# A change to a kernel

A Trainium2 kernel in Tile. Each change is traced through the code before it is run; then its result is given, and at the end why.

## The inputs

From the reference program:

~~~python
D_MODEL = 1024
BATCH = 1
SEQ = 256
DEPTH = 2
GRID_W = 64
CTX_LEN = 256
N_MIXERS = 2
N_MOD = 6
NORM_EPS = 1e-6
POS_BASE = 10000.0
RNN_WIDTH = 1280
RNN_HEADS = 5
RNN_BLOCK = RNN_WIDTH // RNN_HEADS
CONV_WIDTH = 4
CONV_PAD_LEFT = 2
CONV_PAD_RIGHT = CONV_WIDTH - 1 - CONV_PAD_LEFT
LRU_C = 8.0
LAMBDA_MIN = 0.9
LAMBDA_MAX = 0.999
SGU_WIDTH = 2048
SGU_HEADS = 8
SGU_GROUP = SGU_WIDTH // SGU_HEADS
CHUNK = 128
N_EXPERTS = 64
TOP_K = 8
N_GROUPS = 8
TOPK_GROUPS = 4
EXPERTS_PER_GROUP = N_EXPERTS // N_GROUPS
EXPERT_FF = 256
SHARED_FF = 256
ROUTED_SCALE = 2.5
MOE_BLOCK = 128
kernel_name = 'hybrid_rglru_sgu_moe_dit'
_first_inputs = setup_inputs
_narrow_inputs = setup_inputs
~~~

The reference program's inputs, by name, type and shape:

~~~text
x: float32 [1, 256, 1024]
c: float32 [1, 1024]
ctx: float32 [1, 256, 1024]
c_ctx: float32 [1024]
ada_w: float32 [2, 1024, 6144]
ada_b: float32 [2, 6144]
mix_norm_g: float32 [2, 1024]
ffn_norm_g: float32 [2, 1024]
a_w_in: float32 [1, 1024, 2560]
a_conv_w: float32 [1, 4, 1280]
a_conv_b: float32 [1, 1280]
a_gate_r_w: float32 [1, 2, 5, 256, 256]
a_gate_r_b: float32 [1, 2, 1280]
a_gate_i_w: float32 [1, 2, 5, 256, 256]
a_gate_i_b: float32 [1, 2, 1280]
a_lambda: float32 [1, 2, 1280]
a_w_out: float32 [1, 1280, 1024]
b_w_in: float32 [1, 1024, 4096]
b_ln_g: float32 [1, 2048]
b_ln_b: float32 [1, 2048]
b_w_s: float32 [1, 8, 128, 128]
b_b_s: float32 [1, 8, 128]
b_w_out: float32 [1, 2048, 1024]
router_w: float32 [2, 1024, 64]
router_b: float32 [2, 64]
moe_w_gu: float32 [2, 64, 1024, 512]
moe_w_down: float32 [2, 64, 256, 1024]
shared_w_gu: float32 [2, 1024, 512]
shared_w_down: float32 [2, 256, 1024]
final_norm_g: float32 [1024]
~~~

## The kernel

This version passes the check below. Parts that the changes do not touch are left out, as marked.

~~~python
from collections import deque
from contextlib import ExitStack
import numpy as np
import concourse.bass as bass
import concourse.tile as tile
from concourse import mybir
from concourse.bass import ds
F32 = mybir.dt.float32
F32R = mybir.dt.float32r
BF = mybir.dt.bfloat16
I32 = mybir.dt.int32
AF = mybir.ActivationFunctionType
OP = mybir.AluOpType
P = 128
D = 1024
KD = 8
T = 256
# ... lines 18 to 35 left out
def make_plan():
    by = {}
    for r, u in enumerate(UNITS):
        by.setdefault(u, []).append(r)
    order = list(range(TOP))
    groups = []
    for kind in BATCHES:
        units = []
        for u in KINDS[kind]:
            r = by[u].pop(0)
            order.append(r)
# ... lines 47 to 54 left out
def spans(units):
    out = []
    i = 0
    while i < 4:
# ... lines 59 to 61 left out
        out.append((units[i][0], units[i][1], 32 * i, 32 * n))
        i += n
    return out
def runs(units):
    wide = spans(units)
    w = 128
    while any(n % w or o % w for _, _, o, n in wide):
# ... lines 69 to 72 left out
def batch_tiles():
    seen, out = set(), []
    for b in range(NG // 2):
        new = []
        for g in GROUPS[2 * b:2 * b + 2]:
            n = []
            for q, _ in g:
                if q not in seen:
                    seen.add(q)
                    n.append(q)
            new.append(n)
        top = [TOP_AT[b]] if b in TOP_AT else []
        if b == NG // 2 - 1:
            assert not top
            out.append([(p, q) for n in new for p in range(3) for q in n])
            continue
        out.append([(p, q) for n in (new[0], top, new[1]) for p in range(2) for q in n]
# ... lines 90 to 93 left out
def make_consts():
    parts = []
    def put(name, a):
        o = sum(p.shape[1] for p in parts)
        COLS[name] = (o, a.shape[1])
        parts.append(np.ascontiguousarray(a, dtype=np.float32))
    i = np.arange(P)
    put("ident", np.eye(P))
# ... lines 102 to 128 left out
    both = [e.reshape(-1, 4, P).transpose(2, 1, 0).reshape(P, -1) for e in (er, ec)]
    return np.ascontiguousarray(np.concatenate(both, axis=1).astype(np.float32))
def prep(i):
# ... lines 132 to 171 left out
    o["m_dn"] = g["moe_w_down"].reshape(128, 2, P, 2, 512).transpose(0, 2, 3, 1, 4).reshape(128, P, 2048)
    o["s_gu"] = g["shared_w_gu"].reshape(2, 2, 4, P, 512).transpose(0, 1, 3, 2, 4).reshape(2, 2, P, 2048)
    o["s_dn"] = g["shared_w_down"].reshape(2, 2, P, 2, 512).transpose(0, 2, 3, 1, 4).reshape(2, P, 2048)
    o = {k: np.ascontiguousarray(v) for k, v in o.items()}
# ... lines 176 to 183 stand in the diff
        self.loads, self.tiles, self.where = [], [], []
        self.slots = deque()
        self.freed, self.taken = set(), 0
        self.ready = {None}
        self.now, self.dma, self.due, self.since = 0.0, 0.0, [], {}
    def arrival(self, n):
        self.pump()
        return self.due[n] if n < len(self.due) else 1e9
    def grow(self, pool, name, n):
        self.slots.extend((pool, f"{name}{i}") for i in range(n))
        self.pump()
    def add(self, name, fn, need=None):
        self.loads.append((name, fn, need))
    def pump(self):
        while len(self.tiles) < len(self.loads) and self.slots:
            name, fn, need = self.loads[len(self.tiles)]
            if need not in self.ready:
                break
            w = self.slots.popleft()
            t = w[0].tile([P, 2048], F32, name=w[1])
            self.where.append(w)
            self.tiles.append(t)
            self.dma = max(self.dma, self.since.get(w, 0.0)) + LOAD
            self.due.append(self.dma + LATE)
            fn(t)
# ... lines 209 to 213 left out
    def tile(self, n):
        self.pump()
        assert n < len(self.tiles), (n, self.loads[n][0])
        return self.tiles[n]
    def free(self, n):
        self.freed.add(n)
        self.since[self.where[n]] = self.now
        self.slots.append(self.where[n])
# ... lines 222 to 232 left out
def _body(nc, tc, a, pp, rp, ps, ps1, dr):
    V, S, G, PE = nc.vector, nc.scalar, nc.gpsimd, nc.tensor
    st = Stream(nc)
    def mm(out, lhsT, rhs, start, stop):
        PE.matmul(out, lhsT, rhs, start=start, stop=stop, skip_group_check=True)
    def mm3(out, wh, wl, xh, xl, start, stop):
        mm(out, wh, xh, start, False)
        mm(out, wh, xl, False, False)
        mm(out, wl, xh, False, stop)
    def bank(shape=(P, 512)):
        return ps.tile(list(shape), F32, name="b")
    def bcast_row(src, n, off=0):
        return bass.AP(tensor=src.tensor, offset=src.offset + off, ap=[[0, P], [1, n]])
    def w(name, ap, need=None, parts=None):
        def fn(t):
            if parts is None:
# ... lines 249 to 253 left out
        st.add(name, fn, need)
# ... lines 255 to 262 left out
    for h in range(5):
        for e in [x for p in zip("ACB", FILL[h]) for x in p]:
            if isinstance(e, str):
                plan0.append((e, h))
# ... lines 267 to 271 left out
    for kind, i in plan0[1:]:
        if kind == "A":
            w("a_in", a["a_in"][5 + i])
        elif kind == "B":
            w("gate", None, parts=[a["a_gr"][i], a["a_gi"][i]])
# ... lines 277 to 286 left out
    def moe_loads(l):
        tiles = [x for b in BATCH_TILES for x in b]
        for i, (part, q) in enumerate(tiles):
            halves = [slice(0, 1024), slice(1024, 2048)] if i >= len(tiles) - SPLIT else [slice(0, 2048)]
            def fn(t, q=q, part=part, l=l, halves=halves):
# ... lines 292 to 301 left out
            st.add(f"m{part}", fn, ("order", l))
# ... lines 303 to 337 left out
    C = {k: cst[:, o:o + n] for k, (o, n) in COLS.items()}
    ident = C["ident"]
# ... lines 340 to 348 left out
    for v in range(2):
        S.activation(out=stat[:, :, v], in_=ccs[:, v, :], func=AF.Silu)
# ... lines 351 to 364 left out
        S.activation(out=warm_t, in_=onesf[:, 0:1], func=func)
    ada_ps = {}
    def ada_mm(n, k, p):
        t = st.tile(n)
        for j in range(4):
            mm(p[32 * j:32 * j + 32, :], stat[:, k, :], t[:, 512 * j:512 * (j + 1)], k == 0, k == 7)
        st.free(n)
    def ada_done(l, c, p, tmp, name, bufs):
        r = tmp.tile([P, 512], F32, name=name, bufs=bufs)
        V.transpose(out=r, in_=p)
        r = r.rearrange("p (b r) -> p b r", b=16)
        V.tensor_tensor(out=mod[:, l, 2 * c:2 * c + 2, :], in0=r[:, :, 0].rearrange("p (v k) -> p v k", v=2),
                        in1=adab[:, l, 2 * c:2 * c + 2, :], op=OP.add)
    def ada_half(n, i, p):
        t = st.tile(n)
        for k in range(2):
            for j in range(4):
                mm(p[32 * j:32 * j + 32, :256], stat[:, 2 * i + k, :], t[:, 1024 * k + 256 * j:1024 * k + 256 * j + 256], i + k == 0, i + k == 4)
        st.free(n)
    def ada_quarter(n, i, p):
        t = st.tile(n)
        for k in range(4):
            for j in range(4):
                mm(p[32 * j:32 * j + 32, :P], stat[:, 4 * i + k, :], t[:, 512 * k + P * j:512 * k + P * j + P], i + k == 0, i + k == 4)
        st.free(n)
    def ada_quarter_done(b, p, tmp):
        r = tmp.tile([P, 512], F32, name="hf", bufs=4)[:, :P]
        V.transpose(out=r, in_=p[:, :P])
        r = r.rearrange("p (v k r) -> p v k r", v=2, k=2)
        ks = slice(2 * b, 2 * b + 2)
        for x, to in ((0, mod[:, 0, 0:2, ks]), (1, modc[:, :, ks])):
            V.tensor_tensor(out=to, in0=r[:, :, :, x], in1=adab[:, 0, 0:2, ks], op=OP.add)
    def ada_half_done(v, p, tmp, name, bufs):
        r = tmp.tile([P, 512], F32, name=name, bufs=bufs)[:, :256]
        V.transpose(out=r, in_=p[:, :256])
        V.tensor_tensor(out=mod[:, 1, v, :], in0=r.rearrange("p (b r) -> p b r", b=8)[:, :, 0], in1=adab[:, 1, v, :], op=OP.add)
    def ada_step(l, c, k, tmp):
        if k == 0:
            ada_ps[l, c] = bank() if (l, c) == (1, 1) else ps1.tile([P, 512], F32, name="s")
        ada_mm(st.reserve("ada"), k, ada_ps[l, c])
        if k == 7:
            ada_done(l, c, ada_ps[l, c], tmp, "hf", 4)
    def scale_of(out, sc, g):
        V.scalar_tensor_tensor(out=out, in0=sc, scalar=1.0, in1=g, op0=OP.add, op1=OP.mult)
    def rsqrt(m, n):
# ... lines 410 to 412 left out
        V.tensor_scalar(out=q.bitcast(I32), in0=m.bitcast(I32), scalar1=1, scalar2=None, op0=OP.logical_shift_right)
        V.tensor_scalar(out=h, in0=m, scalar1=-0.5, scalar2=None, op0=OP.mult)
        V.tensor_scalar(out=y.bitcast(I32), in0=q.bitcast(I32), scalar1=-1, scalar2=0x5F3759DF, op0=OP.mult, op1=OP.add)
        cols = [slice(i, i + 1) for i in range(n)]
        for _ in range(3):
# ... lines 418 to 424 left out
        V.reciprocal(out=q, in_=m)
        S.activation(out=y, in_=q, func=AF.Sqrt)
        V.scalar_tensor_tensor(out=m, in0=m, scalar=-0.5, in1=y, op0=OP.mult, op1=OP.mult)
        V.tensor_tensor(out=m, in0=m, in1=y, op=OP.mult)
        V.scalar_tensor_tensor(out=y, in0=m, scalar=1.5, in1=y, op0=OP.add, op1=OP.mult)
    def rstd_of(p, n, out, dg=None):
        m = pp.tile([P, n], F32, name=f"rs_m{n}")
        V.tensor_scalar(out=m, in0=p, scalar1=1.0 / D, scalar2=EPS, op0=OP.mult, op1=OP.add)
        y = pp.tile([P, n], F32, name=f"rq_y{n}")
        root(m, y, n)
        dg = rs_d if dg is None else dg
        nd = dg.shape[1]
        def spread():
            for i in range(n):
                V.tensor_scalar(out=dg[:, i % nd, :], in0=ident, scalar1=y[:, i:i + 1], scalar2=None, op0=OP.mult)
                mm(out[:, i * P:(i + 1) * P], onesf, dg[:, i % nd, :], i == 0, True)
        return y, spread
    def splitter(tmp, tiles, eng, bufs=4):
        out = []
        def get(q, last=None):
            while len(out) < min(q + 3, last or 4 * len(tiles)):
                i, c = divmod(len(out), 4)
                t = st.tile(tiles[i])[:, 512 * c:512 * c + 512]
                hi = tmp.tile([P, 512], F32R, name="wh", bufs=bufs)
                lo = tmp.tile([P, 512], F32R, name="wl", bufs=bufs)
                S.copy(out=hi, in_=t)
                eng(i, c).tensor_tensor(out=lo, in0=t, in1=hi.bitcast(F32), op=OP.subtract)
                out.append((hi, lo))
# ... lines 453 to 456 left out
    def cut(parts, c):
        return [x[:, c * P:c * P + P] for x in parts]
    class Tail:
        def __init__(self, tmp, l, gain, rw, name, bufs, per=2, some=6):
            self.per, self.some = per, some
            self.tmp, self.l, self.gain, self.router = tmp, l, gain, rw is not None
# ... lines 463 to 470 left out
            if rw is not None:
# ... lines 472 to 474 left out
                V.tensor_tensor(out=rws, in0=rw, in1=s2.unsqueeze(2).to_broadcast([P, 8, 64]), op=OP.mult)
                for k in range(8):
                    self._mm(self.sh, mod[:, l, 3, k:k + 1].to_broadcast([P, P]), rw[:, k, :], k == 7)
        def _mm(self, out, lhsT, rhs, stop):
            mm(out, lhsT, rhs, self.first, stop)
# ... lines 480 to 510 left out
    def mixer0(rx):
      with tc.tile_pool(name="m0", bufs=1) as mp, tc.tile_pool(name="m0t", bufs=2) as tp:
# ... lines 513 to 524 left out
        pe = tp.tile([P, 272], F32, name="T", bufs=2)
# ... lines 526 to 537 left out
        for half, e in ((0, pe[:, :16].rearrange("p (k r) -> p k r", k=4).unsqueeze(3).to_broadcast([P, 4, 4, 64])),
                        (1, pe[:, 16:].rearrange("p (k c) -> p k c", k=4).unsqueeze(2).to_broadcast([P, 4, 4, 64]))):
# ... lines 540 to 544 left out
        for half in range(2):
# ... lines 546 to 556 left out
        _, spread = rstd_of(p[:, 0:4], 4, rsb, tp.tile([P, 4, P], F32, name="hf", bufs=4))
# ... lines 558 to 574 left out
        wq = splitter(tp, [2] + [base + i for i in users[1:]], split_eng)
# ... lines 576 to 594 left out
                f = tp.tile([P, 2, T], F32, name="hf", bufs=4)
# ... lines 596 to 656 left out
        def B(h, q):
            warm(AF.Exp)
            uc, us = ucs.pop(h)
            y = ys[h] = tp.tile([P, 2, T], F32, name="hf", bufs=4)
            for jt in range(2):
                ft = 2 * h + jt
                ta, te, ti = (tp.tile([P, 2, 512], F32, name=n, bufs=2) for n in ("T", "Tt", "I"))
                for g in range(2):
                    for d in range(2):
                        p = bank()
                        for k in range(2):
                            mm3(p, *cut(wq(q + 2 * jt + g), 2 * d + k), us[:, 0, k, :], us[:, 1, k, :], k == 0, k == 1)
                        S.activation(out=(ta, ti)[g][:, d, :], in_=p, func=AF.Tanh, scale=0.5, bias=(rb_, ib_)[g][:, d, ft:ft + 1])
                if jt:
                    wq(q + 5)
# ... lines 672 to 675 left out
                uv = uc[:, jt].rearrange("p s t -> p (s t)").unsqueeze(1).to_broadcast([P, 2, 512])
                V.scalar_tensor_tensor(out=te, in0=ta, scalar=1.0, in1=te, op0=OP.add, op1=OP.mult)
                V.tensor_scalar(out=ta, in0=te, scalar1=-1.0, scalar2=1.0, op0=OP.mult, op1=OP.add)
                V.scalar_tensor_tensor(out=te, in0=te, scalar=2.0, in1=te, op0=OP.subtract, op1=OP.mult)
                V.scalar_tensor_tensor(out=ti, in0=ti, scalar=1.0, in1=uv, op0=OP.add, op1=OP.mult)
                held.append((h, jt, y, ta, te, ti))
        def B_end(h, jt, y, ta, te, ti):
# ... lines 683 to 695 left out
            if jt:
                if h < 4:
                    done.append(h)
                else:
                    gated(h)
        def Cg(i, q):
            p = bank()
            for j in range(2):
                for k in range(8):
                    mm3(p[:, j * T:(j + 1) * T], *cut(wq(q + 2 * j + k // 4), k % 4), h0(0, k)[:, :T], h0(1, k)[:, :T], k == 0, k == 7)
            gs[i] = tp.tile([P, 2, T], F32, name="hf", bufs=4)
            S.activation(out=gs[i].rearrange("p f t -> p (f t)"), in_=p, func=AF.Gelu_apprx_tanh)
        ob = {}
        def release():
            if held:
                B_end(*held.popleft())
        def gated(h):
            yv, gv = ys.pop(h), gs.pop(h)
            hi, lo = (z[:, 2 * h:2 * h + 2, :] for z in (zh, zl))
            V.tensor_tensor(out=yv, in0=yv, in1=gv, op=OP.mult)
            (G if h < 4 else V).tensor_copy(out=hi, in_=yv)
            (G if h < 4 else V).tensor_tensor(out=lo, in0=yv, in1=hi.bitcast(F32), op=OP.subtract)
        def O(i, q):
            ob[i] = bank()
            if i == 0:
                release()
            for j in range(2):
                for f in range(8):
                    mm3(ob[i][:, j * T:(j + 1) * T], *cut(wq(q + 2 * j + f // 4), f % 4), zh[:, f, :], zl[:, f, :],
# ... lines 725 to 727 left out
        def Q(_, q):
            wq(q + 1)
            for i in range(4):
                for j in range(2):
                    for f in range(2):
                        mm3(ob[i][:, j * T:(j + 1) * T], *cut(wq(q + 2 * f + i // 2), 2 * i % 4 + j), zh[:, 8 + f, :], zl[:, 8 + f, :],
# ... lines 734 to 738 left out
        for i, (kind, j) in enumerate(plan0):
            if kind == "F":
                l, c, k = fillers[j]
                ada_step(l, c, k, tp)
                wq(4 * sum(u < i for u in users) + 1)
                continue
            if kind == "O" and j == 0:
                tail = Tail(tp, 0, mod[:, 0, 2, :], rw, "hf", 4)
# ... lines 747 to 755 left out
            n = st.reserve({"A": "a_in", "C": "a_in", "B": "gate", "O": "a_out", "Q": "a_out"}[kind])
            deque({"A": A, "B": B, "C": Cg, "O": O, "Q": Q}[kind](j, 4 * users.index(n - base)) or (), 0)
            if kind == "C":
# ... lines 759 to 761 left out
                if j == 3:
                    V.tensor_copy(out=identb, in_=ident)
# ... lines 764 to 769 left out
    def mixer1(tail):
      rsb = bank()
      _, spread = rstd_of(tail.ss, 2, rsb)
      warm(AF.Gelu_apprx_tanh)
      ada_p = bank()
      ada = [st.reserve("ada") for _ in range(4)]
      ada_half(ada[0], 0, ada_p)
      spread()
      for i in range(1, 4):
          ada_half(ada[i], i, ada_p)
      with tc.tile_pool(name="m1", bufs=1) as mp, tc.tile_pool(name="m1t", bufs=2) as tp:
        h1 = mp.tile([P, 2, 8, T], F32R, name="h1")
        s_ = mp.tile([P, 8], F32, name="s_")
        v = [mp.tile([P, 2, 512], F32, name="v", bufs=5) for _ in range(4)]
# ... lines 784 to 786 left out
        def low(k):
            V.scalar_tensor_tensor(out=h1[:, 1, k, :], in0=f[:, k, :], scalar=mod[:, 1, 0, k:k + 1],
                                   in1=h1[:, 0, k, :].bitcast(F32), op0=OP.add, op1=OP.subtract)
# ... lines 790 to 792 left out
        wq = splitter(tp, list(range(base, base + 24)), lambda i, c: G if i in (0, 8) else V)
        for k in range(8):
# ... lines 795 to 798 left out
            if 0 < k < 5:
                wq(k - 3)
        low(7)
        ada_half_done(4, ada_p, tp, "z", 4)
# ... lines 803 to 810 left out
        def proj(c, dst, after):
            pb = [bank(), bank()]
            for k in range(8):
                wts = wq(8 * c + k)
                for tt in range(2):
                    mm3(pb[tt], *(h1[:, x, k, tt * P:(tt + 1) * P] for x in range(2)), *wts, k == 0, k == 7)
            for tt in range(2):
                o = dst(c % 4, tt)
                S.activation(out=o, in_=pb[tt], func=AF.Gelu_apprx_tanh)
                after(tt, c % 4, o)
        rv = []
        def stats():
# ... lines 823 to 825 left out
            rv.append(rsqrt(vr, 2))
        rows = {}
        def ln_rows(c):
            rows[c] = [tp.tile([P, 512], F32, name="z", bufs=4) for _ in range(2)]
            for t, n in zip(rows[c], ("b_lg", "b_lb")):
                S.dma_start(t, bcast_row(a[n], 512, 512 * c))
        def ln_chunk(c):
            lg, lb = rows.pop(c)
            for tt in range(2):
                o = v[c][:, tt, :]
                V.tensor_scalar(out=o, in0=o, scalar1=mv[:, tt, 0:1], scalar2=rv[0][:, tt:tt + 1], op0=OP.subtract, op1=OP.mult)
                G.tensor_tensor(out=o, in0=o, in1=lg, op=OP.mult)
                G.tensor_tensor(out=o, in0=o, in1=lb, op=OP.add)
# ... lines 839 to 844 left out
        def proj_u(c):
            pb = [bank(), bank()]
            for k in range(8):
# ... lines 848 to 854 left out
                if (c, k) in GATE_AT:
                    b = GATE_AT.index((c, k))
                    gt.append(spatial(b))
                    if b < c:
                        gate(b)
# ... lines 860 to 862 left out
                wts = wq(8 * (4 + c) + k)
                for i in range(4):
                    mm3(pb[i // 2][:, T * (i % 2):T * (i % 2) + T], *cut(wts, i), h1[:, 0, k, :], h1[:, 1, k, :],
                        k == 0 and i % 2 == 0, k == 7)
            return pb
        def gelu(c, i, p):
            S.activation(out=u[:, 4 * c + 2 * i:4 * c + 2 * i + 2, :].rearrange("p f t -> p (f t)"), in_=p, func=AF.Gelu_apprx_tanh)
        def spatial(c):
            t = mp.tile([P, 4, T], F32, name="v", bufs=5)
            for i in range(2):
                p = bank()
                for j in range(2):
                    for tt in range(2):
                        mm(p[:, T * j + P * tt:T * j + P * tt + P], v[c][:, tt, P * (2 * i + j):P * (2 * i + j) + P], ws[:, 2 * c + i, :],
                           j == 0 and tt == 0, True)
                V.tensor_tensor(out=t[:, 2 * i:2 * i + 2, :].rearrange("p f (n q) -> p (f n) q", q=P),
                                in0=p.rearrange("p (n q) -> p n q", q=P),
                                in1=bs[:, 2 * c + i, :].unsqueeze(1).to_broadcast([P, 4, P]), op=OP.add)
            return t
        def gate(c):
            for i in range(2):
                t = gt[c][:, 2 * i:2 * i + 2, :]
                V.tensor_tensor(out=t, in0=t, in1=u[:, 4 * c + 2 * i:4 * c + 2 * i + 2, :], op=OP.mult)
        def split(c, i):
            if c not in zl:
                zl[c] = mp.tile([P, 4, T], F32R, name="v", bufs=5)
            t = gt[c][:, 2 * i:2 * i + 2, :]
            hi = zh(c)[:, 2 * i:2 * i + 2, :]
            S.copy(out=hi, in_=t)
            (G if c > 1 and i else V).tensor_tensor(out=zl[c][:, 2 * i:2 * i + 2, :], in0=t, in1=hi.bitcast(F32), op=OP.subtract)
        gt, zl, zs = [], {}, []
        def zh(c):
            if len(zs) <= min(c, 1):
                zs.append(mp.tile([P, 12 if c else 4, T], F32R, name="h1" if c else "z0"))
            return zs[0] if c == 0 else zs[1][:, 4 * c - 4:4 * c, :]
        for c in range(4):
            pu = proj_u(c)
            if c < 3:
                for i in range(2):
                    gelu(c, i, pu[i])
                if c < len(gt):
                    gate(c)
# ... lines 905 to 908 left out
        gate(3)
        wq(64)
        for c in range(2, 4):
            for i in range(2):
                split(c, i)
            wq(63 + c)
        tl = Tail(tp, 1, mod[:, 1, 2, :], rw, "z", 4)
        for dt in range(8):
            p = bank()
            for f in range(16):
                mm3(p[:, :T], *cut(wq(64 + 4 * dt + f // 4), f % 4), zh(f // 4)[:, f % 4, :], zl[f // 4][:, f % 4, :], f == 0, f == 15)
# ... lines 920 to 925 left out
    def moe(l, tail):
      rsb = bank()
      with tc.tile_pool(name=f"e{l}", bufs=1) as mp, tc.tile_pool(name=f"e{l}t", bufs=2) as tp:
# ... lines 929 to 931 left out
        def into_x(d, y):
            V.scalar_tensor_tensor(out=xT[:, d, :], in0=y, scalar=mod[:, l, 5, d:d + 1], in1=xT[:, d, :], op0=OP.mult, op1=OP.add)
        ups = deque()
# ... lines 935 to 943 stand in the diff
            while ups:
# ... lines 945 to 997 stand in the diff
        sgu = [st.reserve("s_gu") for _ in range(2)]
        if l == 0:
            ada = {k: st.reserve("ada") for k in range(LATE_FILL, 8)}
            ada_p = ada_ps[1, 1]
            for k in range(LATE_FILL, 8):
                ada_mm(ada[k], k, ada_p)
        else:
            ada = [st.reserve("ada") for _ in range(4)]
            ada_p = bank()
            for i in range(2):
                ada_half(ada[i], i, ada_p)
# ... lines 1009 to 1019 stand in the diff
        warm(AF.Silu)
        sc = mp.tile([P, 2, 64], F32, name="sc")
        for tt in range(2):
            V.scalar_tensor_tensor(out=sc[:, tt, :], in0=tail.rt[:, tt, :], scalar=rstd[:, tt:tt + 1], in1=tail.csh, op0=OP.mult, op1=OP.add)
        S.activation(out=sc, in_=sc, func=AF.Tanh, scale=0.5)
        spread()
# ... lines 1026 to 1032 stand in the diff
            G.tensor_tensor(out=hT[:, k, :], in0=xT[:, k, :], in1=rsc, op=OP.mult)
            S.activation(out=hT[:, k, :], in_=hT[:, k, :], func=AF.Identity, scale=s2[:, k:k + 1], bias=mod[:, l, 3, k:k + 1])
            S.copy(out=hh[:, k, :], in_=hT[:, k, :])
        def h_low(k):
            (G if k < 3 else V).tensor_tensor(out=hl[:, k, :], in0=hT[:, k, :], in1=hh[:, k, :].bitcast(F32), op=OP.subtract)
        for k in range(4):
            h_part(k)
            if k:
                h_low(k - 1)
        for k in range(4, 6):
            h_part(k)
        sel = mp.tile([P, 2, 64], F32, name="sel")
        V.scalar_tensor_tensor(out=sel, in0=sc, scalar=0.5, in1=rb[:, l, :].unsqueeze(1).to_broadcast([P, 2, 64]), op0=OP.mult, op1=OP.add)
        gm = mp.tile([P, 2, 8, 8], F32, name="gm")
        for tt in range(2):
            for g in range(8):
                V.max(out=gm[:, tt, g, :], in_=sel[:, tt, 8 * g:8 * g + 8])
        gs = mp.tile([P, 2, 8], F32, name="gs")
        V.tensor_tensor(out=gs, in0=gm[:, :, :, 0], in1=gm[:, :, :, 1], op=OP.add)
        m8 = mp.tile([P, 2, 8], F32, name="m8")
        for tt in range(2):
# ... lines 1054 to 1058 left out
        V.tensor_scalar(out=kp, in0=kp, scalar1=-2e38, scalar2=-1e30, op0=OP.is_gt, op1=OP.mult)
        selv = sel.rearrange("p t (g e) -> p (t g) e", g=8)
        V.tensor_tensor(out=selv, in0=selv, in1=kp.rearrange("p t g -> p (t g)").unsqueeze(2).to_broadcast([P, 16, 8]), op=OP.add)
        m8b = mp.tile([P, 2, 8], F32, name="m8b")
        mk = mp.tile([P, 2, 64], F32, name="mk")
        for tt in range(2):
            V.max(out=m8b[:, tt, :], in_=sel[:, tt, :])
            V.match_replace(out=mk[:, tt, :], in_to_replace=m8b[:, tt, :], in_values=sel[:, tt, :], imm_value=-3e38)
        V.tensor_scalar(out=mk, in0=mk, scalar1=-2e38, scalar2=None, op0=OP.is_le)
        mb = mp.tile([P, 2, 2, 64], BF, name="mb")
        V.tensor_copy(out=mb, in_=mk.unsqueeze(2).to_broadcast([P, 2, 2, 64]))
        if l == 0:
            ada_done(1, 1, ada_p, tp, "hf", 2)
        pc = bank()
        pos = pc[:, 0:128].rearrange("p (t e) -> p t e", t=2)
        nrow, ncol = pc[:, 128:192], pc[:, 192:193]
        for tt in range(2):
            mm(ncol, mb[:, tt].rearrange("p c e -> p (c e)"), onesb[:, 0:1], tt == 0, tt == 1)
        for tt in range(2):
            mm(nrow, onesb, mb[:, tt, 0, :], False, tt == 1)
# ... lines 1079 to 1085 stand in the diff
        V.tensor_scalar(out=kc, in0=ncol, scalar1=64.0, scalar2=C["kcol"], op0=OP.mult, op1=OP.add)
        kr = mp.tile([P, 64], F32, name="kr")
        V.scalar_tensor_tensor(out=kr, in0=nrow, scalar=64.0, in1=C["krow"], op0=OP.mult, op1=OP.add)
        junk = rs_d[:, 0, :]
        rank = mp.tile([P, 1], F32, name="rank")
        V.scalar_tensor_tensor(out=junk[:, :64], in0=kr, scalar=kc, in1=onesf[:, :64], op0=OP.is_gt, op1=OP.mult, accum_out=rank)
        pb = mp.tile([P, 128], F32, name="pb")
        V.scalar_tensor_tensor(out=pb, in0=C["rk"], scalar=rank, in1=C["blk"], op0=OP.is_equal, op1=OP.mult)
        po = bank()
        mm(po[0:1, 0:64], C["ecol"][0:64, :], pb[0:64, 0:64], True, True)
        order = mp.tile([1, 64], I32, name="order")
        V.tensor_scalar(out=order, in0=po[0:1, 0:64], scalar1=float(64 * l), scalar2=None, op0=OP.add)
        orders[l] = order
        st.ready.add(("order", l))
        st.now = st.dma = max(st.now, st.dma)
        st.pump()
        V.tensor_scalar(out=sc, in0=sc, scalar1=0.5, scalar2=0.5, op0=OP.mult, op1=OP.add)
        V.tensor_copy(out=nc_, in_=ncol)
        V.scalar_tensor_tensor(out=ag[:, :, 0:64], in0=pos, scalar=1.0, in1=mk, op0=OP.add, op1=OP.mult)
        for tt in range(2):
            V.scalar_tensor_tensor(out=ag[:, tt, 64:], in0=sc[:, tt, :], scalar=1.0, in1=mk[:, tt, :],
                                   op0=OP.mult, op1=OP.mult, accum_out=gsum[:, tt:tt + 1])
        V.reciprocal(out=gsum, in_=gsum)
        for tt in range(2):
            V.tensor_scalar(out=ag[:, tt, 64:], in0=ag[:, tt, 64:], scalar1=gsum[:, tt:tt + 1], scalar2=2.5, op0=OP.mult, op1=OP.mult)
        pt = bank()
        for tt in range(2):
            PE.transpose(pt[:, tt * P:(tt + 1) * P], ag[:, tt, :], ident)
        agt.append(mp.tile([P, T], F32, name="agt"))
        V.tensor_copy(out=agt[0], in_=pt[:, :T])
        for k in range(6, 8):
            h_part(k)
        for k in range(3, 8):
            h_low(k)
        up(2)
        if l:
            ada_half_done(5, ada_p, tp, "hf", 2)
        cape = mp.tile([P, 1], F32, name="cape")
        V.scalar_tensor_tensor(out=junk[:, :64], in0=pb[:, :64], scalar=1.0, in1=C["cap"], op0=OP.mult, op1=OP.mult, accum_out=cape)
        over = mp.tile([P, 1], F32, name="over")
        V.tensor_tensor(out=over, in0=nc_, in1=cape, op=OP.is_gt)
        up(0)
        p1, p2 = bank(), bank()
        mm(p1[:, :T], pb, agt[0], True, True)
        aqt = mp.tile([P, T], BF, name="aqt")
        V.tensor_copy(out=aqt, in_=p1[:, :T])
        for tt in range(2):
            mm(p2[:, tt * P:(tt + 1) * P], agt[0][:, tt * P:(tt + 1) * P], pb, tt == 0, True)
        agq = mp.tile([P, 2, 128], F32, name="agq")
        V.tensor_copy(out=agq, in_=p2[:, :T].rearrange("p (t q) -> p t q", t=2))
        up(4)
        pf = bank()
        mm(pf[0:1, 0:1], over[0:64, :], onesf[0:64, 0:1], True, True)
        flag = mp.tile([1, 1], I32, name="flag")
        V.tensor_copy(out=flag, in_=pf[0:1, 0:1])
        def overflow():
            fv = nc.values_load(flag[0:1, 0:1], min_val=0, max_val=64)
            with tc.If(fv > 0):
                pg = bank()
                mm(pg[0:64, :T], ident[:, 64:128], agt[0], True, True)
                lgt = tp.tile([P, T], F32, name="h", bufs=2)
                V.tensor_scalar(out=lgt[0:64, :], in0=agt[0][0:64, :], scalar1=cape[0:64, :], scalar2=None, op0=OP.is_gt)
                V.tensor_tensor(out=lgt[0:64, :], in0=lgt[0:64, :], in1=pg[0:64, :T], op=OP.mult)
                scr = dr.tile([64, T], F32, name=f"scr{l}")
                nc.sync.dma_start(scr, lgt[0:64, :])
                wo = tp.tile([P, 2048], F32, name="Y", bufs=2)
# ... lines 1152 to 1158 stand in the diff
                        for k in range(4):
                            for f in range(4):
                                mm(pq[f // 2][:, T * (f % 2):T * (f % 2) + T], wo[:, 512 * k + f * P:512 * k + f * P + P], hT[:, 4 * i + k, :],
                                   i + k + f % 2 == 0, i == 1 and k == 3)
                    pv = [p.rearrange("p (k t) -> p k t", k=2) for p in pq]
                    S.activation(out=fv, in_=pv[0], func=AF.Silu)
                    V.tensor_tensor(out=fv, in0=fv, in1=pv[1], op=OP.mult)
                    V.tensor_tensor(out=fv, in0=fv, in1=gr.unsqueeze(1).to_broadcast([P, 2, T]), op=OP.mult)
                    nc.sync.dma_start(wo, a["m_dn"][ds(r + 64 * l, 1)].rearrange("o p f -> (o p) f"))
                    for dt in range(8):
                        p = bank()
                        for k in range(2):
                            mm(p[:, :T], wo[:, 1024 * (dt // 4) + 512 * k + dt % 4 * P:1024 * (dt // 4) + 512 * k + dt % 4 * P + P], fv[:, k, :], k == 0, k == 1)
                        into_x(dt, p[:, :T])
        Ss, STs, xgs, gts = {}, {}, {}, {}
        def build_s(b):
            s = tp.tile([P, 2, 256], F32R, name="S", bufs=2)
            Ss[b] = s
            for i in range(2):
                for q, j, o, wd in spans(GROUPS[2 * b + i]):
                    for tt in range(2):
                        (G if b else V).tensor_scalar(out=s[:, tt, i * P + o:i * P + o + wd], in0=C["iota1"][:, j:j + wd],
                                        scalar1=agq[:, tt, q:q + 1], scalar2=None, op0=OP.is_equal)
        xt = mp.tile([P, 2, 2, D], F32R, name="xt")
        def gather(b, half):
            if half == 0:
                xgs[b] = tp.tile([P, 8, 256], F32, name="xg", bufs=1)
            xg, s = xgs[b], Ss[b]
            for d2 in range(2 * half, 2 * half + 2):
                p = bank()
                for i in range(2):
                    for n in range(4):
                        mm(p[:, 256 * i:256 * i + 256], xt[:, n // 2, n % 2, (2 * d2 + i) * P:(2 * d2 + i + 1) * P], s[:, n % 2, :], n == 0, n == 3)
                o = xg[:, 2 * d2:2 * d2 + 2, :].rearrange("p a s -> p (a s)")
                if d2 % 2:
                    S.copy(out=o, in_=p)
                else:
                    V.tensor_copy(out=o, in_=p)
        def slot_side(g):
            s = Ss[g // 2]
            p = bank()
            rr = runs(GROUPS[g])
            for q, j, o, wd in rr:
                mm(p[o:o + wd, :T], identb[:, q:q + 1].to_broadcast([P, wd]), aqt, True, True)
            sT = tp.tile([P, T], F32R, name="ST", bufs=4)
            V.tensor_scalar(out=sT, in0=p[:, :T], scalar1=C["jcol"][:, g:g + 1], scalar2=None, op0=OP.is_equal)
            STs[g] = sT
            p = bank()
            for q, j, o, wd in rr:
                for tt in range(2):
                    mm(p[o:o + wd, 0:1], s[:, tt, (g % 2) * P + o:(g % 2) * P + o + wd].bitcast(F32), agq[:, tt, 64 + q:65 + q], tt == 0, tt == 1)
            gt = tp.tile([P, 1], F32, name="gt", bufs=6)
            V.tensor_copy(out=gt, in_=p[:, 0:1])
            gts[g] = gt
        wt = {}
        last_use = {}
        for g, us in enumerate(GROUPS):
            for q, _ in us:
                last_use[q] = g
        hts, ys = {}, {}
        def take_batch(b):
            for part, q in BATCH_TILES[b]:
                wt.setdefault(q, [None] * 3)[part] = st.reserve(f"m{part}")
        gu = {}
        def gate_up(g, ks=range(8)):
            xg = xgs[g // 2]
            b0 = (g % 2) * P
            if 0 in ks:
                gu[g] = bank()
            p = gu[g]
            rr = runs(GROUPS[g])
            for k in ks:
                for q, j, o, wd in rr:
                    mm(p[o:o + wd, :], xg[:, k, b0 + o:b0 + o + wd], st.tile(wt[q][k // 4])[:, 512 * (k % 4):512 * (k % 4) + 512], k == 0, k == 7)
                if k % 4 == 3:
                    for q in sorted({u[0] for u in GROUPS[g]}):
                        if last_use[q] == g:
                            st.free(wt[q][k // 4])
# ... lines 1237 to 1239 left out
            S.activation(out=h, in_=p[:, :256], func=AF.Silu)
            V.tensor_tensor(out=h, in0=h, in1=p[:, 256:], op=OP.mult)
            hts[g] = h
        def flip(g):
            h = hts[g]
            p = bank()
            for k in range(2):
                PE.transpose(p[:, k * P:(k + 1) * P], h[:, k * P:(k + 1) * P], ident)
            o = tp.tile([P, 2, P], F32, name="ht", bufs=2)
            S.copy(out=o, in_=p[:, :256].rearrange("p (k s) -> p k s", k=2))
            hts[g] = o
        def down(g):
# ... lines 1252 to 1254 left out
            for c in range(2):
                p = bank()
                for k in range(2):
                    for q, j, o, wd in rr:
                        mm(p[o:o + wd, :], o_[:, k, o:o + wd], st.tile(wt[q][2])[:, 1024 * c + 512 * k:1024 * c + 512 * k + 512], k == 0, k == 1)
                hi = y[:, 0, 512 * c:512 * c + 512]
                S.activation(out=hi, in_=p, func=AF.Copy, scale=gts[g])
                V.scalar_tensor_tensor(out=y[:, 1, 512 * c:512 * c + 512], in0=p, scalar=gts[g], in1=hi.bitcast(F32),
                                       op0=OP.mult, op1=OP.subtract)
            ys[g] = y
            for q in sorted({u[0] for u in GROUPS[g]}):
                if last_use[q] == g:
                    st.free(wt[q][2])
        def scatter(b, tl=None):
            for d2 in range(4):
                p = bank()
                for i in range(2):
                    for n in range(4):
                        g = 2 * b + n // 2
                        mm(p[:, 256 * i:256 * i + 256], ys[g][:, n % 2, (2 * d2 + i) * P:(2 * d2 + i + 1) * P], STs[g], n == 0, n == 3)
# ... lines 1275 to 1281 left out
        def spend(what):
            st.now += COST[what]
        build_s(0)
        for tt in range(2):
            for half in range(2):
                p = bank()
                for k in range(4):
                    PE.transpose(p[:, k * P:(k + 1) * P], hT[:, 4 * half + k, tt * P:(tt + 1) * P], ident)
                hi = xt[:, 0, tt, 512 * half:512 * half + 512]
                S.copy(out=hi, in_=p)
                V.tensor_tensor(out=xt[:, 1, tt, 512 * half:512 * half + 512], in0=p, in1=hi.bitcast(F32), op=OP.subtract)
        up(4)
        gather(0, 0)
        gather(0, 1)
        spend("gather")
        spend("gather")
        overflow()
        for b in range(NB):
            if b + 1 < NB:
                build_s(b + 1)
# ... lines 1302 to 1308 stand in the diff
                for part in range(2):
                    until([wt[q][part] for q in qs])
                    gate_up(g, range(4 * part, 4 * part + 4))
                    spend("half")
                slot_side(g)
                spend("side")
                if i == 0 and b:
                    scatter(b - 1)
                    spend("scatter")
            def second(i):
                g = 2 * b + i
                flip(g)
                if b + 1 < NB:
                    gather(b + 1, i)
                    spend("gather")
                until([wt[q][2] for q in sorted({u[0] for u in GROUPS[g]})])
                down(g)
                spend("down")
            for step in (first, second) if b + 1 < NB else ():
                for i in range(2):
                    step(i)
# ... lines 1330 to 1333 left out
        up(len(ups))
        tl = Tail(tp, l, None, None, "xg", 1, 8, 2)
        warm(AF.Sqrt)
        scatter(NB - 1, tl)
# ... lines 1338 to 1343 left out
        pt = [bank() for _ in range(4)]
        def turn():
            for k in range(8):
                V.tensor_scalar(out=xo[:, k, :], in0=xT[:, k, :], scalar1=later["fing"][:, k:k + 1], scalar2=None, op0=OP.mult)
                for tt in range(2):
                    PE.transpose(pt[2 * tt + k // 4][:, k % 4 * P:k % 4 * P + P], xo[:, k, tt * P:(tt + 1) * P], ident)
# ... lines 1350 to 1378 left out
~~~

## The check

Each version is built for the chip and then run in the instruction-level simulator with its race detector on. The run must end, and the outputs must be finite and agree with the reference within bounds. A version can fail by a data race, a semaphore race, a deadlock, NaN or inf, wrong values, a read of memory that it has not written, or a refusal by the build. The simulator fills memory that was never written with NaN and refuses most reads of bytes that still belong to an earlier tile. Tile gives a tile its slot at its first write; tiles of one tag take their slots in the order in which the code first writes them, while other ready work may be reordered; a deadlock over slots is found when the kernel is built. The race detector takes semaphore waits and drains, with what follows from them, as order. Queue order serves between TensorE's matmuls and transposes, except in the row-tile case below; on another engine it does not order a compute instruction's write after an earlier compute instruction's read, whatever the distance. It also counts as data races, when nothing orders them, two engines on one PSUM bank and 32-partition quadrant, reads included; two matmuls from different row tiles of one tiling mode into one bank and quadrant; and two Pool instructions in which different Q7 cores both read or both write the same 16 partitions, the cores being counted from each operand's start partition. A wait on an engine's compute instruction covers its earlier compute instructions. Most reads of SBUF or PSUM bytes last written under another tensor's name are refused, padding included.

## Change 1, to the kernel above

~~~diff
--- before.py
+++ after.py
@@ -176,8 +176,9 @@
     o["pe"] = make_pe()
     o["cst"] = CONSTS
     return o
-LOAD, LATE = 2.94, -0.3
-COST = dict(step=1.3, down2=3.12, ready=1.44, half=3.65, side=1.0, scatter=3.5, flip=0.25, gather=2.19, down=3.72)
+LOAD, LATE = 2.6, -0.3
+COST = dict(step=1.46, down2=2.95, half=3.6, side=0.6, scatter=4.0, flip=0.25, gather=2.0, down=3.6)
+READY = 5.0
 class Stream:
     def __init__(self, nc):
         self.nc = nc
@@ -935,9 +936,11 @@
         def up(n):
             for _ in range(n):
                 if ups:
-                    fn, tile_, cost = ups.popleft()
+                    fn, tile_, cost, at = ups.popleft()
                     if tile_ is not None:
                         st.now = max(st.now, min(st.arrival(tile_), 1e8))
+                    if at:
+                        st.now = max(st.now, at[0])
                     fn()
                     st.now += cost
         def until(tiles):
@@ -945,53 +948,56 @@
                 t = max(st.arrival(n) for n in tiles)
                 if t <= st.now:
                     break
-                n = ups[0][1]
-                if t < 1e8 and n is not None and st.arrival(n) >= t:
+                _, n, _, at = ups[0]
+                if t < 1e8 and (n is not None and st.arrival(n) >= t or at and at[0] >= t):
                     break
                 up(1)
             st.now = max(st.now, max(st.arrival(n) for n in tiles))
         def lower(i, c):
             return V if c % 2 else G
-        def over_all(ns, eng=None):
+        def over_all(ns, gate=None, eng=None):
             wq = splitter(tp, ns, eng or lower, 3)
-            f, p = [], []
+            p, out, at = [], [], []
             def step(k, x):
                 if k + x == 0:
                     p.extend(ps1.tile([P, 512], F32, name="s") for _ in range(2))
+                if (k, x) == (7, 0) and gate is not None:
+                    p.append(bank())
+                    mm(p[2][:, :T], gate.to_broadcast([P, P]), agt[0], True, True)
                 wts = wq(k)
                 for j in range(2):
                     mm3(p[x][:, T * j:T * j + T], *cut(wts, 2 * x + j), hh[:, k, :], hl[:, k, :], k == 0 and j == 0, k == 7)
                 if k + x == 8:
-                    f.append(tp.tile([P, 512], F32, name="hf", bufs=2))
-                    S.activation(out=f[0], in_=p[0], func=AF.Silu)
-                    V.tensor_tensor(out=f[0], in0=f[0], in1=p[1], op=OP.mult)
-            ups.append((lambda: wq(-1), ns[0], 0.0))
-            ups.extend([(lambda k=k, x=x: step(k, x), ns[min(k + 2, 7) // 4], COST["step"] / 2) for k in range(8) for x in range(2)])
-            return f
-        def all_down(f, n, gate):
+                    finish()
+                    at.append(st.now + COST["step"] / 2 + READY)
+            def finish():
+                f = p[1]
+                fv = f.rearrange("p (k t) -> p k t", k=2)
+                hi = tp.tile([P, 2, T], F32R, name="fh", bufs=2)
+                lo = tp.tile([P, 2, T], F32R, name="fl", bufs=2)
+                S.activation(out=p[0], in_=p[0], func=AF.Silu)
+                V.tensor_tensor(out=f, in0=p[0], in1=f, op=OP.mult)
+                if gate is not None:
+                    V.tensor_tensor(out=fv, in0=fv, in1=p[2][:, :T].unsqueeze(1).to_broadcast([P, 2, T]), op=OP.mult)
+                S.copy(out=hi, in_=fv)
+                V.tensor_tensor(out=lo, in0=fv, in1=hi.bitcast(F32), op=OP.subtract)
+                out.extend((hi, lo))
+            ups.append((lambda: wq(-1), ns[0], 0.0, None))
+            ups.extend([(lambda k=k, x=x: step(k, x), ns[min(k + 2, 7) // 4], COST["step"] / 2, None) for k in range(8) for x in range(2)])
+            return out, at
+        def all_down(f, n):
+            f, at = f
             wq = splitter(tp, [n], lower, 3)
-            hi, lo = [], []
-            def ready():
-                hi.append(tp.tile([P, 2, T], F32R, name="fh", bufs=1))
-                lo.append(tp.tile([P, 2, T], F32R, name="fl", bufs=1))
-                fv = f[0].rearrange("p (k t) -> p k t", k=2)
-                if gate is not None:
-                    p = bank()
-                    mm(p[:, :T], gate.to_broadcast([P, P]), agt[0], True, True)
-                    V.tensor_tensor(out=fv, in0=fv, in1=p[:, :T].unsqueeze(1).to_broadcast([P, 2, T]), op=OP.mult)
-                S.copy(out=hi[0], in_=fv)
-                V.tensor_tensor(out=lo[0], in0=fv, in1=hi[0].bitcast(F32), op=OP.subtract)
-                wq(-1)
             def step(c):
                 pb2 = [bank(), bank()]
                 for k in range(2):
                     wts = wq(2 * c + k)
                     for d in range(4):
-                        mm3(pb2[d // 2][:, T * (d % 2):T * (d % 2) + T], *cut(wts, d), hi[0][:, k, :], lo[0][:, k, :], k == 0 and d % 2 == 0, k == 1)
+                        mm3(pb2[d // 2][:, T * (d % 2):T * (d % 2) + T], *cut(wts, d), f[0][:, k, :], f[1][:, k, :], k == 0 and d % 2 == 0, k == 1)
                 for d in range(4):
                     into_x(4 * c + d, pb2[d // 2][:, T * (d % 2):T * (d % 2) + T])
-            ups.append((ready, n, COST["ready"]))
-            ups.extend([(lambda c=c: step(c), n, COST["down2"]) for c in range(2)])
+            ups.append((lambda: wq(-1), n, 0.0, None))
+            ups.extend([(lambda c=c: step(c), n, COST["down2"], at) for c in range(2)])
         agt = []
         st.dma = st.now
         st.due = [min(x, st.now) for x in st.due]
@@ -1009,11 +1015,11 @@
         ngu = [[st.reserve("n_gu") for _ in range(2)] for _ in range(NAT)]
         sdn = st.reserve("s_dn")
         ndn = [st.reserve("n_dn") for _ in range(NAT)]
-        prev = (over_all(sgu, lambda i, c: G if i == 0 and c < 2 else lower(i, c)), sdn, None)
+        prev = (over_all(sgu, eng=lambda i, c: G if i == 0 and c < 2 else lower(i, c)), sdn)
         for e in range(NAT):
-            f = over_all(ngu[e])
+            f = over_all(ngu[e], ident[:, 64 + e:65 + e])
             all_down(*prev)
-            prev = (f, ndn[e], ident[:, 64 + e:65 + e])
+            prev = (f, ndn[e])
         all_down(*prev)
         up(1)
         rstd, spread = rstd_of(tail.ss, 2, rsb)
@@ -1026,7 +1032,7 @@
         if l:
             for i in range(2, 4):
                 ada_half(ada[i], i, ada_p)
-        rsc = tp.tile([P, 512], F32, name="fl", bufs=1)[:, :T]
+        rsc = tp.tile([P, 512], F32, name="fl", bufs=2)[:, :T]
         S.copy(out=rsc, in_=rsb[:, :T])
         hT = tp.tile([P, 8, T], F32, name="Y", bufs=2)
         def h_part(k):
@@ -1079,7 +1085,7 @@
         mm(pos[:, 0, :], ltrib, mb[:, 0, 0, :], False, True)
         mm(pos[:, 1, :], ltrib, mb[:, 1, 0, :], False, False)
         mm(pos[:, 1, :], onesb, mb[:, 0, 0, :], False, True)
-        ag = tp.tile([P, 512], F32, name="fh", bufs=1)[:, :T].rearrange("p (t e) -> p t e", t=2)
+        ag = tp.tile([P, 512], F32, name="fh", bufs=2)[:, :T].rearrange("p (t e) -> p t e", t=2)
         gsum = mp.tile([P, 2], F32, name="gsum")
         nc_ = mp.tile([P, 1], F32, name="nc_")
         kc = mp.tile([P, 1], F32, name="kc")
@@ -1152,7 +1158,7 @@
                 with tc.For_i(0, E, 1) as r:
                     gr = tp.tile([P, T], F32, name="h", bufs=2)
                     nc.sync.dma_start(gr, scr[ds(r, 1), :].to_broadcast([P, T]))
-                    fv = tp.tile([P, 512], F32, name="fl", bufs=1).rearrange("p (k t) -> p k t", k=2)
+                    fv = tp.tile([P, 512], F32, name="fl", bufs=2).rearrange("p (k t) -> p k t", k=2)
                     pq = [bank() for _ in range(2)]
                     for i in range(2):
                         nc.sync.dma_start(wo, a["m_gu"][ds(r + 64 * l, 1), i].rearrange("o p f -> (o p) f"))
@@ -1302,7 +1308,7 @@
             take_batch(b)
             if b in TOP_AT:
                 q = TOP_AT[b]
-                all_down(over_all(wt[q][:2]), wt[q][2], pb[:, 64 + q:65 + q])
+                all_down(over_all(wt[q][:2], pb[:, 64 + q:65 + q]), wt[q][2])
             def first(i):
                 g = 2 * b + i
                 qs = sorted({u[0] for u in GROUPS[g]})
~~~

### Trace

1. The diff, hunk by hunk.
   - Constants: `LOAD` and `COST` get new values, "ready" goes, and `READY = 5.0` arrives. All of these feed only the trace-time clock.
   - `up` and `until`: entries of `ups` become 4-tuples with `at`, a list holding a time.
   - `over_all`: gains `gate`. It appends a third PSUM tile `p[2]` at (k, x) = (7, 0), and a new `finish()` works in PSUM on `p[0]`, `p[1]`, `p[2]`, then writes `hi`/`lo` under tags "fh"/"fl". The "hf" tile goes.
   - `all_down`: loses `ready()` and `gate`, and reads `f[0]`, `f[1]`.
   - Callers: the gate moves from `all_down` to `over_all`, for NAT and TOP_AT.
   - `rsc`, `ag` and the overflow `fv`: `bufs=1` becomes `bufs=2` on "fl"/"fh".

2. The queue. Do all entries have four fields? The `over_all` entries end in `None`; the `all_down` entries end in `None` or `at`. `up` unpacks four, and `until` unpacks `_, n, _, at`. `COST["ready"]` has no remaining printed user. Could `at[0]` be read while empty? Both sites test `at` first. `until` leaves by `break` or consumes an entry, so it cannot spin. An arrival of 1e9 skips the break and drains the queue, as before. Closed.

3. Does `out` exist when `all_down` uses it? The queue runs over(s_gu), over(n0), down(s_gu), over(n1), down(n0), and so on. Each `over_all` puts in 1 + 16 entries. `finish` runs at k + x == 8, which with x in {0, 1} is only (7, 1), its last entry. Each down comes later, so `f[0]` and `f[1]` are filled. The lists are shared by reference, so unpacking `f, at = f` early is harmless.

4. `agt[0]` at (7, 0). Before `agt.append`, the printed code runs only `up(1)`, the first `wq(-1)`. The printed `up(2)`, `up(0)`, `up(4)`, `up(4)` make 11 in all, still inside the first `over_all`, which has gate None. The gated ones come after `agt[0]` is written. `pb` is also built before the TOP_AT loop. Both operands of the gate matmul are F32 in SBUF, K = 128, M = 128, N = 256, and the output is half a bank. Legal.

5. "fh"/"fl" slots. With `bufs=2`, `finish` of n0 writes a second pair while the s_gu pair waits for its down. Then down(s_gu) frees one, and `finish` of n1 takes it. The maximum is two live pairs. `rsc` and `ag` are written before any `finish`: after 11 entries, at `overflow()`, no `finish` has run. The last uses of `rsc` (`h_part(7)`) and of `ag` (the transposes) are traced earlier than the first `finish`. No cycle of slots. The added space is one 2 KiB slot per tag, 4 KiB per partition. The total cannot be formed from the printed lines.

6. Splitter buffers "wh"/"wl", `bufs=3`. `wq(k)` fills up to k + 2, so at most three are live. At k = 7 the count stops at 8, and the next entry's `wq(-1)` makes two after (7, 1) has read its last. The moved `wq(-1)` of `all_down` stands directly before its two steps. Closed.

7. PSUM tiles. `p[0]` and `p[1]` come from `ps1`, `p[2]` from `ps`. Between (7, 0) and (7, 1), a `gate_up` bank and others may be taken, but they finish without `p[2]`. Slots come from the free ones. The number of `ps` buffers is in left-out lines. No cycle is shown.

8. `finish()` line by line, with memories.
   - `S.activation(out=p[0], in_=p[0], func=AF.Silu)`: PSUM in, PSUM out, fp32, ScalarE. Legal, and ordered after the matmuls by Tile's dependency tracking.
   - `V.tensor_tensor(out=f, in0=p[0], in1=f, op=OP.mult)` with `f = p[1]`. Here `in0` is a [128, 512] tile of `ps1` and `in1` is another tile of `ps1`. Both are tensor inputs in PSUM.
   - `V.tensor_tensor(out=fv, in0=fv, in1=p[2]...)`: `fv` is a view of `p[1]`, and `p[2]` is a bank. Again both are PSUM.
   - `S.copy(out=hi, in_=fv)` and the subtract with `in1=hi.bitcast(F32)` have one PSUM input each. Legal.

9. Are two PSUM inputs allowed on VectorE? The Trainium skill's PSUM page says a VectorE instruction may take at most one tensor input from PSUM, and that trn2 reads the second as zeros without an error. The exceptions it names are pointer scalars and the MATCH_VALUE_LOAD pairs. `p[1]` is a full stream, so neither exception applies.
   The removed lines kept the rule. The Silu result went to `f[0]`, an SBUF tile of "hf", and was multiplied by `p[1]`; the gate product took `f[0]` and one PSUM tile. The overflow path still does this: `S.activation(out=fv, in_=pv[0], ...)` into SBUF, then times `pv[1]`.

10. Is `ps1` PSUM? `ps1.tile([P, 512], F32, name="s")` is the matmul target in `step`, and matmuls write only to PSUM. So the violation is real on the first ungated call, the shared expert in `moe(0)`, and in every later call. If it were let through as on the chip, `p[1]` would read as zero, `hi` and `lo` would be zero, and the shared and resident experts would drop out: finite wrong values.

11. Other places. `into_x` reads one PSUM tile plus SBUF `xT`. `hi` and `lo` are written whole before the downs read them. VectorE's fp32 writes to PSUM have the allowed 4-byte width. No unordered pair was found: ScalarE, VectorE and TensorE on these banks are chained through the same tiles.

12. Weighing. The queue, slots and gate order hold. The two multiplies with both tensor inputs in PSUM break an operand rule of the engine on every schedule, and they are met while the instructions are being built. A refusal of the operands is therefore the likeliest first failure. Wrong values come next, if the pair goes through with the second input read as zeros; a pass remains if neither the build nor the simulator holds to that rule.

Verdict before the run: the build refuses it (chance of passing: 24 in 100).

### Result

The version was refused by the build.

~~~text
AssertionError: tensor_tensor: in0 and in1 cannot both be in PSUM; an instruction reads at most one non-scalar input from PSUM (copy one to SBUF first)
  line 944, in up: fn()
  line 986, in <lambda>: ups.extend([(lambda k=k, x=x: step(k, x), ns[min(k + 2, 7) // 4], COST["step"] / 2, None) for k in range(8) for x in range(2)])
  line 971, in step: finish()
  line 979, in finish: V.tensor_tensor(out=f, in0=p[0], in1=f, op=OP.mult)
~~~

## Trying a fix

Steps 8 and 9 found this fault. Line 979 of the message is the first multiply of `finish`, where `in0=p[0]` and `in1=f` are both `ps1` tiles. The gate multiply, `fv` with `p[2]`, breaks the same rule and needs the same SBUF `f`.

~~~diff
--- before.py
+++ after.py
@@ -972,10 +972,10 @@
                     at.append(st.now + COST["step"] / 2 + READY)
             def finish():
-                f = p[1]
+                f = tp.tile([P, 512], F32, name="hf", bufs=2)
                 fv = f.rearrange("p (k t) -> p k t", k=2)
                 hi = tp.tile([P, 2, T], F32R, name="fh", bufs=2)
                 lo = tp.tile([P, 2, T], F32R, name="fl", bufs=2)
-                S.activation(out=p[0], in_=p[0], func=AF.Silu)
-                V.tensor_tensor(out=f, in0=p[0], in1=f, op=OP.mult)
+                S.activation(out=f, in_=p[0], func=AF.Silu)
+                V.tensor_tensor(out=f, in0=f, in1=p[1], op=OP.mult)
                 if gate is not None:
                     V.tensor_tensor(out=fv, in0=fv, in1=p[2][:, :T].unsqueeze(1).to_broadcast([P, 2, T]), op=OP.mult)
~~~

With `f` in SBUF, each multiply of `finish` reads one PSUM tile, `p[1]` or `p[2]`. The tag "hf" with two buffers is already used by `ada_done` and `ada_half_done` in this pool, so it should add no space, and each tile dies inside `finish`. The extra slots of "fh" and "fl", 4 KiB per partition, and the new load order under the changed clock were hidden so far and may still fail. Chance of passing: 77 in 100.

The patched version was refused by the build.

~~~text
ValueError: Not enough space for pool "e0t" with 60.1875 kb per partition, max_allocated=0 in MemoryType.SB. There was 56.65625 kb per partition left
  Pool allocated at kernel.py:929
  line 1382, in kernel: build(nc, tc, aps)
  line 226, in build: with es:
~~~

### A second try, on top of the first

The first fault is gone: the multiplies build, and a second fault that it hid shows. The pool "e0t" asks for 60.1875 kb with 56.65625 left, so 3.53125 must go. The printed tags give "Y" 16, "wh" and "wl" 12, "xg" 8, "fh" and "fl" 8, "hf", "S" and "ST" 4 each, "h" and "ht" likely 2 each, and "gt" 0.1875, which makes 60.1875. The change's second slots of "fh" and "fl" added 4. Its pairs need them, since one pair waits for its down while the next is written. Dropping "hf" altogether gives back 4. Its printed users here are `finish`, `ada_done` and `ada_half_done`. At (7, 1) only item 7 of "wh" is live, so `f` can take a free slot there. Both ada tiles come before any `finish` and fit "fh" beside `ag`.

~~~diff
--- before.py
+++ after.py
@@ -972,5 +972,5 @@
                     at.append(st.now + COST["step"] / 2 + READY)
             def finish():
-                f = tp.tile([P, 512], F32, name="hf", bufs=2)
+                f = tp.tile([P, 512], F32, name="wh", bufs=3)
                 fv = f.rearrange("p (k t) -> p k t", k=2)
                 hi = tp.tile([P, 2, T], F32R, name="fh", bufs=2)
@@ -1075,5 +1075,5 @@
         V.tensor_copy(out=mb, in_=mk.unsqueeze(2).to_broadcast([P, 2, 2, 64]))
         if l == 0:
-            ada_done(1, 1, ada_p, tp, "hf", 2)
+            ada_done(1, 1, ada_p, tp, "fh", 2)
         pc = bank()
         pos = pc[:, 0:128].rearrange("p (t e) -> p t e", t=2)
@@ -1126,5 +1126,5 @@
         up(2)
         if l:
-            ada_half_done(5, ada_p, tp, "hf", 2)
+            ada_half_done(5, ada_p, tp, "fh", 2)
         cape = mp.tile([P, 1], F32, name="cape")
         V.scalar_tensor_tensor(out=junk[:, :64], in0=pb[:, :64], scalar=1.0, in1=C["cap"], op0=OP.mult, op1=OP.mult, accum_out=cape)
~~~

The pool should fall to 56.1875, below 56.65625 and equal to its total before the change. All moved tiles are 2 KiB, like their new tags. `f` dies inside `finish`, before the next splitter fills "wh", and the ada tiles die at once, so no cycle of slots arises. The risks left are a use of "hf" in left-out lines and the load order under the new clock, which has not yet been checked. Chance of passing: 82 in 100.

The patched version passed the check.

The pass confirms that `finish` builds with `f` in SBUF and that the pool fits without "hf". It does not show a run on a chip. The patch cures both faults. It gives up the change's in-place work in `p[0]` and `p[1]`, and `f` and the ada tiles now share slots of "wh" and "fh". No run tested the three tag edits singly. That no left-out line of this pool keeps "hf" was a guess.

## Why change 1 failed

The Trainium skill's PSUM page allows a VectorE instruction one tensor input from PSUM, and the build holds to it. Before the change, the SBUF tile of "hf" kept both multiplies within that rule.

The second fault is one of space. A pool reserves, for each tag, its number of buffers times its largest tile, whether or not the tiles are live together. A tag costs its space as long as one tile names it. The change took "hf" out of `over_all`, but `ada_done` for l == 0 and `ada_half_done` for l == 1 still named it with two buffers. So nothing was freed against the second slots of "fh" and "fl", and the failing version was already too large. Its operand fault stopped the build earlier. The first try added no space of its own; it only let the build get as far as the pool's allocation.

On a chip. The build refuses this version, so no program exists and nothing reaches a chip.

The trace in hindsight. Steps 8 to 10 decided the first fault: both inputs of the first multiply traced to `ps1`, then set against the one-PSUM-input rule, with the removed "hf" tile named as what had kept it.

Step 12 left open whether the builder enforces the rule; the first message settles that it does. The wrong-values alternative of step 10 was never reached.

Step 5 counted the added 4 KiB rightly and left the total open, and that is where the second fault lay. The printed tags of the pool already sum to the 60.1875 kb of the second message, 4 more than before the change, so nothing was given back; the room left for the pool is not printed. Step 1 says that the "hf" tile goes; the tag stayed. Step 7 rested on left-out lines for the number of `ps` buffers; the patched version still reads `p[2]` and keeps "fh" and "fl" at two buffers, and it passes.

To carry over. When a change drops an SBUF staging tile and computes in place on matmul outputs, trace both tensor inputs of each VectorE instruction, views included, to their pools: at most one may be in PSUM. Then add up the SBUF pool by tags: dropping a tile frees nothing while another tile keeps its tag at the same size and number of buffers.
